# A change to a kernel

A Trainium2 kernel in raw Bass. Each change is traced through the code before it is run; then its result is given, and at the end why.

## The inputs

From the reference program:

~~~python
D_MODEL = 1024
BATCH = 1
SEQ = 256
DEPTH = 1
MLA_HEADS = 8
MLA_NOPE = 64
MLA_ROPE = 32
MLA_QK = MLA_NOPE + MLA_ROPE
MLA_V = 64
MLA_W = MLA_HEADS * MLA_V
MLA_Q_RANK = 256
MLA_KV_RANK = 128
ROPE_THETA = 10000.0
Q_BLOCK = 128
RWKV_HEADS = 8
RWKV_N = 64
RWKV_W = RWKV_HEADS * RWKV_N
DECAY_LORA = 64
AAA_LORA = 64
GATE_LORA = 128
MIX_W = MLA_W + RWKV_W
MLA_IN = MLA_Q_RANK + MLA_KV_RANK + MLA_ROPE
RWKV_IN = 3 * RWKV_W + DECAY_LORA + AAA_LORA + GATE_LORA
IN_W = MLA_IN + RWKV_IN
N_GROUPS = 4
EXPERTS_PER_GROUP = 8
N_EXPERTS = N_GROUPS * EXPERTS_PER_GROUP
TOP_K = 2
D_EXPERT = 256
NORM_EPS = 1e-6
LNX_EPS = 64e-5
DEPTH_2 = 2
D_PLE = 256
D_POOL = 512
D_CONV = D_MODEL - D_POOL
POOL_WINDOWS = (2, 4, 8, 16)
N_POOL_GROUPS = len(POOL_WINDOWS)
POOL_GROUP_DIM = D_POOL // N_POOL_GROUPS
CONV_WIDTH = 31
D_IN_PROJ = D_POOL + 2 * D_CONV
D_FF_DENSE = 2816
N_EXPERTS_2 = 8
D_FF_EXPERT = 3584
N_DENSE = (DEPTH_2 + 1) // 2
N_MOE = DEPTH_2 // 2
LN_EPS = 1e-5
def setup_inputs(seed=0):
    out = dict(first_inputs(seed))
    for name, value in second_inputs(seed + 1).items():
        if name != "x":
            out[name + "_2"] = value
    return out
def setup_inputs(seed=0):
    import zlib
    import numpy as np
    out = dict(_drawn_inputs(seed))
    spreads = {}
    factors = {'g_cq': 39.512,
     'rw_k_k': 44.671,
     'rw_k_a': 3.895,
     'rw_lnx_g': 7.944,
     'rw_lnx_b': 34.814,
     'b_group': 39.959,
     'b_expert': 22.173,
     'pool_scale_2': 5.848,
     'conv_b_2': 6.229,
     'conv_ln_g_2': 21.887,
     'conv_ln_b_2': 24.998,
     'g_kn': 16.512,
     'g_ckv': 3.293,
     'g_qn': 3.153,
     'g_mla_out': 6.902,
     'g_ffn': 4.526}
    for name, (base, spread) in spreads.items():
        noise = np.random.default_rng([zlib.crc32(name.encode()), seed]).standard_normal(out[name].shape)
        drawn = base * np.exp(spread * noise) if base else spread * noise
        out[name] = __import__('jax').numpy.asarray(drawn.astype(out[name].dtype))
    for name, factor in factors.items():
        out[name] = (out[name] * factor).astype(out[name].dtype)
    return out
~~~

## The kernel

This version passes the check below. Parts that the changes do not touch are left out, as marked.

~~~python
from contextlib import ExitStack
import numpy as np
import concourse.bass as bass
from concourse import mybir
F32 = mybir.dt.float32
I32 = mybir.dt.int32
U32 = mybir.dt.uint32
ALU = mybir.AluOpType
ACT = mybir.ActivationFunctionType
AX_X = mybir.AxisListType.X
RMAX = bass.bass_isa.ReduceOp.max
P = 128
D = 1024
S = 256
TT = S // P
KD = D // P
# ... lines 17 to 33 left out
IN_W = C_W + NF * P
# ... lines 35 to 60 left out
RUN_F = 1792
RUN_PIECE = RUN_F
RUN_BLOCK = RUN_F // 4
RUN_C = RUN_F // P
RUN_PLACES = 18
RING_RUNS = 16
# ... lines 67 to 70 left out
        self.sem = sem
        self.value = {name: n + 1 for n, name in enumerate(names)}
        self.raised = 0
    def raise_by(self, instruction, name):
        self.raised += 1
        assert self.value[name] == self.raised, (name, self.raised)
        instruction.then_inc(self.sem, 1)
# ... lines 78 to 82 left out
        for at, i in enumerate((1, 2, 3, 7, 6, 4, 5)):
# ... lines 84 to 113 left out
STEPS = {
# ... lines 115 to 161 left out
    "block2_pe": [
        "xT mix 0 0", "xT mix 0 2", "xT mix 0 1", "xT mix 0 3", "taps 0", "conv in 0 0", "conv in 0 1", "conv in 0 2",
        "conv 3 0", "pool 0", "conv sum 0", "conv squares 0", "mix 0", "xT ffn 0 0", "xT ffn 0 1", "xT ffn 0 2",
        "xT ffn 0 3", "pT 0", "xT ple 0 0", "xT ple 0 1",
# ... lines 166 to 172 stand in the diff
        "gate 0 3", "pool in 0", "conv 3 0", "squares 0", "conv std 0", "silu 0", "conv out 0", "ln1 std 0 0",
        "xT ffn 0 0", "xT ffn 0 1", "ln1 std 0 1", "xT ffn 0 2", "xT ffn 0 3", "pT 0", "ln2 std 0 0", "xT ple 0 0", "xT ple 0 1", "ln2 std 0 1", "xT ple 0 2", "xT ple 0 3", "ple gate 0 0 0",
        "ple gate 0 0 1", "ple gate 0 1 0", "ple gate 0 1 1", "xT mix 1 0", "xT mix 1 1", "xT mix 1 2", "xT mix 1 3", "gate 1 0", "gate 1 1", "gate 1 2",
# ... lines 176 to 190 stand in the diff
    "dense_dve": dense_dve_steps(),
}
def build(nc, x, positions, g_mix, w_in, g_cq, w_uq, g_ckv, w_uk, w_uv, g_qn, g_kn, g_mla_out, rw_mu, rw_w0, rw_w2,
# ... lines 194 to 197 left out
    with ExitStack() as ctx:
        def sb(name, shape, dtype=F32):
            return ctx.enter_context(nc.sbuf_tensor(name, shape, dtype))
        def sem(name):
            return ctx.enter_context(nc.semaphore(name))
        def steps(name):
            return Steps(sem(name), STEPS[name])
        ring = sb("ring", [P, PLACES * PLACE])
        x_sb = sb("x_sb", [P, TT, D])
        xn = sb("xn", [P, TT, D])
        xT = sb("xT", [P, KD, S])
# ... lines 209 to 212 left out
        before = sb("before", [P, P])
# ... lines 214 to 225 left out
        ps = ctx.enter_context(nc.psum_tensor("ps", [P, 8, 512], F32))
# ... lines 227 to 250 left out
        w_in_sb = cut(ring, 0, KD, IN_W)
# ... lines 252 to 309 left out
        ss_mla, sd_mla, rd_mla = tiny(2), tiny(2), tiny(2)
# ... lines 311 to 317 stand in the diff
        consts = steps("consts")
# ... lines 319 to 328 left out
        x_ga, x_sc, x_scT = cut(work, 0, TT, 2, P), cut(work, 512, TT, 2, P), cut(work, 1024, 2, TT, P)
        x_mid = [cut(work, 1536 + 1792 * i, 1792) for i in range(3)]
        x_y = [cut(work, 6912 + D * i, D) for i in range(2)]
# ... lines 332 to 344 left out
        diffs, w2 = rt(2, 5), rt(2, 2)
        gp = rt(2)
        comb8, mask8 = rt(2, 8), rt(2, 8)
        comb, mask, slot = rt(2, E1), rt(2, E1), rt(2, E1)
        over, over8 = rt(1), rt(8)
# ... lines 350 to 375 left out
        lnp = cut(work, 10040, 4, D)
# ... lines 377 to 383 left out
        gate_s = cut(work, 0, TT, D)
# ... lines 385 to 398 left out
        stats = cut(small, 300, TT, 2, 6)
        mv = cut(small, 324, TT, 2)
        rstd = cut(small, 328, TT)
        ld_rtr, ld_conv, ld_pool, ld_lnp, ld_p = sem("ld_rtr"), sem("ld_conv"), sem("ld_pool"), sem("ld_lnp"), sem("ld_p")
        m1 = {k: steps(f"moe1_{k}") for k in ("pe", "act", "dve")}
        piece1 = [sem(f"piece1_{i}") for i in range(HALVES)]
        ahead1 = [sem(f"ahead1_{i}") for i in range(AHEAD)]
        used1 = sem("used1")
        q_sel, q_gath, q_xg, q_scT, q_silu, q_hid, q_hT, q_hTs, q_yg, q_scat, q_add, q_turn = (
            sem("q_" + n) for n in ("sel", "gathered", "xg", "scT", "silu", "hidden", "hT", "hTs", "yg", "scattered", "added",
                                    "turned"))
        landed = [sem(f"landed_{n}") for n in range(PLACES)]
        used = sem("used")
        bl = {k: steps(f"block2_{k}") for k in ("pe", "act", "dve")}
        dn = {k: steps(f"dense_{k}") for k in ("pe", "act", "dve")}
        e_sel, e_gath, e_xg, e_scT, e_turn, e_silu, e_hid, e_hT, e_hTs, e_yg, e_scat, e_add = (
            sem("e_" + n) for n in ("sel", "gathered", "xg", "scT", "turned", "silu", "hidden", "hT", "hTs", "yg", "scattered", "added"))
# ... lines 416 to 422 stand in the diff
        last_cut = [sem(f"last_cut_{n}") for n in range(2)]
        more_done1, more_done2, more_added1 = sem("more_done1"), sem("more_done2"), sem("more_added1")
# ... lines 425 to 431 stand in the diff
            return (4, 6, 2, 4, 5, 2, 7)[i]
# ... lines 433 to 444 left out
        DOWN = [4] * 5 + [2]
# ... lines 446 to 479 left out
        MIX = [("conv", 0), ("conv", 1), ("in", 0), ("pw", 0), ("out", 0), ("out", 1)]
# ... lines 481 to 487 left out
        MOE0 = MIX1 + len(MIX)
        def read(n):
            return used, n + 1
        def read_moe(what, u):
            return MOE0 + N_EATEN - E2 * len(MOE) + MOE.index((what, u)) + 1
        RUNS = ((0,), (1, 2), (3,), (4, 5), (6, 7))
        TEAMS = ((0, 1), (2, 3), (4,))
        RANKS = (0, 3, 4, 1, 5, 6, 2, 7)
        CAPS = (CAP2, SMALL, SMALL, CAP2, SMALL, SMALL, 96, 32)
# ... lines 497 to 503 stand in the diff
                out.append((m, at, CAPS[m]))
# ... lines 505 to 530 left out
        EATEN = pieces_in_order()
        EATEN_AT = {v: i for i, v in enumerate(EATEN)}
# ... lines 533 to 545 left out
        EARLY_PAIR = tuple((m, "w1", 0, 6) for m in RUNS[1])
        SENT = [PAIRS_FIRST[i] for i in FIRST_SENT] + [EARLY_PAIR]
# ... lines 548 to 558 stand in the diff
        for i, pair in enumerate(SENT):
            old = (None, None)
            if pair == EARLY_PAIR:
# ... lines 562 to 564 left out
            else:
                old = next(p for p in to_reuse if reuses(PLACE_OF[p[0]], pair))
                to_reuse.remove(old)
                at = PLACE_OF[old[0]]
            for h, v in enumerate(pair):
                PLACE_OF[v] = at + h
# ... lines 571 to 577 stand in the diff
        PLE_PIECES = [v for v in EATEN if PLACE_OF[v] < RING_RUNS and last_in[PLACE_OF[v]] == v][:2 + KD]
        def run_place(i, n=1):
            if i < RING_RUNS:
                return cut(ring, RUN_PIECE * i, n * RUN_PIECE)
            if i >= SPARE_RUN:
                return (x_y_flat[:, 0:RUN_PIECE], x_flat[:, 0:RUN_PIECE], x_mid[1], x_mid[2])[i - SPARE_RUN]
            return cut(lnp.rearrange("p n d -> p (n d)"), RUN_PIECE * (i - RING_RUNS), n * RUN_PIECE)
        def ple_chunk(i):
            return run_place(PLACE_OF[PLE_PIECES[i]])[:, 0:D]
# ... lines 587 to 597 left out
        def piece_landed(v):
            return run_landed[LANDED[v][0]], LANDED[v][1]
        def eaten(r, what, u):
            return used, MOE0 + EATEN_AT[RUNS[r][-1], what, u, KD - 1] + 1
# ... lines 602 to 605 left out
        def fourth(r, u, b):
            return 4 * RUN_AT[r, u] + b + 1
# ... lines 608 to 641 left out
        def _(sp):
            for t in range(TT):
# ... lines 644 to 650 stand in the diff
            wo_rows = w_o[0].rearrange("(k p) n -> p k n", p=P)
            sp.wait_ge(*pe_f("feat 5"))
# ... lines 653 to 722 left out
            def piece(n, src, slot_free=True):
# ... lines 724 to 729 left out
                dst = place(n)
                dst = dst[:, 0:int(np.prod(src.shape[1:]))]
                if len(src.shape) == 3:
                    dst = dst.rearrange("p (a b) -> p a b", a=src.shape[1])
# ... lines 734 to 758 left out
            def ple_pieces(l, n0):
                w_g = ple_gate_w_2[l].rearrange("(k p) n -> p k n", p=P)
# ... lines 761 to 775 left out
            def expert_piece(n, at, what, u):
                dst = place(n)
                if what == "w2":
                    src = exp_w2_2[0][at, u * 512:(u + 1) * 512, :].rearrange("a (j p c) n -> p (a j) (c n)", j=2, p=P)
                    dst = dst.rearrange("p (j n) -> p j n", j=2)
                else:
                    src = (exp_w1_2 if what == "w1" else exp_w3_2)[0][at]
                    src = src.rearrange("a (k p) f -> p (a k) f", p=P)[:, :, u * 512:(u + 1) * 512]
                    dst = chunked(dst, 512)
                sp.dma_start(dst, src).then_inc(landed[(n + 1) % PLACES], 16)
            def ranked(at):
                return bass.ds(sp.value_load(at, min_val=0, max_val=E2 - 1), 1)
            def run_rows_piece(v, at):
# ... lines 789 to 791 left out
                sp.dma_start(run_place(PLACE_OF[v]), src[:, k, u * RUN_F:(u + 1) * RUN_F]).then_inc(piece_landed(v)[0], 16)
            def run_down_pair(pair, at):
                m, what, u, a = pair[0]
                src = exp_w2_2[0][at, u * RUN_F:(u + 1) * RUN_F, :].rearrange("a (p c) n -> p (a c n)", p=P)
                for v in pair:
                    sp.wait_ge(*run_free(v))
                sp.dma_start(run_place(PLACE_OF[pair[0]], 2), src[:, RUN_PIECE * a:RUN_PIECE * (a + 2)]).then_inc(
                    piece_landed(pair[0])[0], 16)
# ... lines 800 to 814 stand in the diff
                        last_pieces(which)
                elif pair[0][1] == "w2":
                    run_down_pair(pair, which[pair[0][0]])
# ... lines 818 to 822 left out
            sp.wait_ge(*bl["dve"]("over"))
            for team in TEAMS:
                members = [m for r in team for m in RUNS[r]]
                which = {0: slice(0, 1)} if 0 in members else {}
# ... lines 827 to 834 left out
            with sp.If(extra2 > 0):
                sp.wait_ge(used, MOE0 + N_EATEN)
                with sp.Fori(E2, E2 + EXTRA) as e:
                    at = ranked(order_i[0:1, bass.ds(e - E2, 1)])
                    for i, (what, u) in enumerate(MOE):
                        n = MOE0 + i
                        sp.wait_ge(used, e * len(MOE) + (n - PLACES + 1 + N_EATEN - E2 * len(MOE)))
                        expert_piece(n, at, what, u)
                sp.wait_ge(more_done2, 1)
            w_g = ple_gate_w_2[1].rearrange("(k p) n -> p k n", p=P)
            w_p = ple_w_2[1].rearrange("(k p) n -> p k n", p=P)
            for i, v in enumerate(PLE_PIECES):
                sp.wait_ge(used, MOE0 + EATEN_AT[v] + 1)
# ... lines 848 to 860 stand in the diff
            def link(ins):
                count[0] += 1
                ins.then_inc(pool_step, 1)
                pool.wait_ge(pool_step, count[0])
# ... lines 865 to 966 left out
        def _(act):
            count = [0]
            def link(ins):
                count[0] += 1
                ins.then_inc(act_step, 1)
                act.wait_ge(act_step, count[0])
# ... lines 973 to 1059 left out
            def sigmoids(to, bank, rows_of, name):
                act.wait_ge(*pe_f(f"low rank {name}"))
                for j in range(J):
                    b = ROWS[rows_of] + j
                    ins = act.activation(to[:, j, :], ps[:, bank + j // 2, (j % 2) * S:(j % 2 + 1) * S], ACT.Sigmoid,
                                         bias=cols[:, b:b + 1])
# ... lines 1066 to 1180 left out
            def mixer_act(l):
# ... lines 1182 to 1211 left out
                for t in range(TT):
                    act.wait_ge(*bd(f"ln1 var {l} {t}"))
# ... lines 1214 to 1216 left out
            def last_tail_act():
                for t in range(TT):
                    act.wait_ge(*bd(f"ln2 var 1 {t}"))
                    ba.raise_by(act.activation(rstd[:, t:t + 1], rstd[:, t:t + 1], ACT.Sqrt), f"ln2 std 1 {t}")
                    for g in range(2):
# ... lines 1222 to 1232 stand in the diff
                    ba.raise_by(act.activation(rstd[:, t:t + 1], rstd[:, t:t + 1], ACT.Sqrt), f"ln2 std 0 {t}")
                    for g in range(2):
                        turned_half("ple 0", 2 * t + g, 6 + g)
                for t in range(TT):
                    for n in range(2):
                        act.wait_ge(*(read(PLE0 + 2) if (t, n) == (1, 1) else bp(f"ple gate 0 {t} {n}")))
# ... lines 1239 to 1260 left out
            act.wait_ge(*bd("diffs"))
            ba.raise_by(act.activation(diffs, diffs, ACT.Exp), "exp")
            def team_act(g):
                team, last = TEAMS[g], g == len(TEAMS) - 1
                for u in range(NU):
# ... lines 1266 to 1271 stand in the diff
                        for b in range(4):
# ... lines 1273 to 1288 stand in the diff
                it = e + E2
                for u in range(UNITS):
                    b = u % 2
                    act.wait_ge(used, it * len(MOE) + read_moe("w1", u))
# ... lines 1293 to 1295 left out
                    if u == 2:
                        act.wait_ge(e_turn, e + 1)
                        act.activation(sc_T, ps[:, 6, 0:2 * P].rearrange("p (t n) -> p t n", t=TT), ACT.Copy).then_inc(e_scT, 1)
                act.wait_ge(used, it * len(MOE) + read_moe("w2", UNITS - 1))
                act.activation(yg.rearrange("p (b n) -> p b n", b=2), ps[:, 4:6, :], ACT.Copy).then_inc(e_yg, 1)
# ... lines 1301 to 1308 left out
        def _(pe):
# ... lines 1310 to 1322 left out
            def early_features(k):
                for i in range(EARLY):
                    for u in range(2):
                        f0 = C_W + (2 * i + u) * P
                        ins = mm(ps[:, 4 + 2 * i + u, 0:S], w_in_sb[:, k, f0:f0 + P], xT[:, k, :], start=(k == 0), stop=(k == KD - 1))
# ... lines 1328 to 1334 stand in the diff
                    if k == KD - 1:
# ... lines 1336 to 1782 left out
            def mixer_pe(l, n0):
# ... lines 1784 to 1869 left out
                ins.then_inc(used, 1)
# ... lines 1871 to 1873 left out
                for t in range(TT):
# ... lines 1875 to 1878 left out
                    else:
                        ins.then_inc(used, 2)
            def last_ple_pe():
# ... lines 1882 to 1901 stand in the diff
                pe.wait_ge(*ba("pT 0"))
                pe.wait_ge(*dd("u4 w2"))
                for t in range(TT):
                    for n in range(2):
                        for k in range(2):
                            ins = mm(ps[:, 2 * t + n, :], pT_last[:, k, t * P:(t + 1) * P], wp[:, k, n * 512:(n + 1) * 512],
                                     start=(k == 0), stop=(k == 1))
                            if (t, n, k) == (0, 0, 0):
                                ins.then_inc(used, 1)
                ins.then_inc(used, 1)
# ... lines 1912 to 1914 left out
                def gate(t, n):
                    for k in range(KD):
                        ins = mm(ps[:, 4 + 2 * t + n, :], xT[:, k, t * P:(t + 1) * P], wg[k // 4][:, k % 4, n * 512:(n + 1) * 512],
                                 start=(k == 0), stop=(k == KD - 1))
                    if (t, n) == (1, 1):
                        ins.then_inc(used, 2)
                    else:
                        bp.raise_by(ins, f"ple gate 0 {t} {n}")
# ... lines 1923 to 1988 left out
            def down_part(j):
# ... lines 1990 to 1994 left out
                last = j == len(DOWN) - 1
                def part(i, left, right):
# ... lines 1997 to 2065 left out
            def rows_piece(r, what, u, k):
# ... lines 2067 to 2071 left out
                for b in range(4):
                    if k == 0:
                        bank_free(r, what, u, b)
                    for m, at, width in tiles_of(r):
                        kw = {} if width == P else {"tile_position": (0, at)}
# ... lines 2077 to 2093 left out
            def run_turned(r, u):
# ... lines 2095 to 2097 left out
                for b in range(4):
# ... lines 2099 to 2104 left out
                    if b == 3 and u == NU - 1:
                        pe.wait_ge(run_sel, selected(r))
                        if r != team[0]:
                            pe.wait_ge(run_scT, r)
# ... lines 2109 to 2111 left out
            def down_piece(r, u, a):
                g = team_of(r)
                bank, turned = 4 + 2 * side_of(r), mid_buffers(r, u)[1]
                if g > 0 and (u, a) == (0, 0):
                    pe.wait_ge(run_add, 2 * (g - 1) + side_of(r) + 1)
                w = {}
# ... lines 2118 to 2138 stand in the diff
                pe.wait_ge(run_scT, team[-1] + 1)
                pe.wait_ge(run_y, team[-1] + 1)
                for t in range(TT):
# ... lines 2142 to 2145 left out
                    ins.then_inc(run_scat, 1)
            def spread_ln_row(n):
                if n == 0:
                    pe.wait_ge(ld_ln_rows, 16 * 2)
                    pe.wait_ge(*ba("pT 1"))
                else:
                    pe.wait_ge(ln_copied, 2)
                one = slice(64 * n, 64 * n + 1)
                for h in range(2):
                    ins = mm(ps[:, 6 + h, :], ones[one, :], x_y[1][one, h * 512:(h + 1) * 512], start=True, stop=True)
                ins.then_inc(ln_spread, 1)
            def team_pe(g):
                team, last = TEAMS[g], g == len(TEAMS) - 1
                for u in range(NU):
                    for r in team:
                        if u == 0:
                            pe.wait_ge(*((run_xg, r + 1) if r else (first_xg, 1)))
                        for k in range(KD):
# ... lines 2164 to 2169 stand in the diff
                            team_scatter(g - 1)
                    for r in team:
                        for k in range(KD):
                            rows_piece(r, "w3", u, k)
                    for r in team:
                        if r != team[0] and u == NU - 1 and not last:
                            pe.wait_ge(run_xg, TEAMS[g + 1][-1] + 1)
                        run_turned(r, u)
                        for a in range(KD):
                            if r == team[0] and u == NU - 1 and not last and a == 4:
                                pe.wait_ge(run_hTs, fourth(r, u, 3))
                                pe.wait_ge(run_scT, r + 1)
# ... lines 2182 to 2189 stand in the diff
                        for k in range(2):
# ... lines 2191 to 2208 stand in the diff
                        for k in range(2):
                            ins = mm(ps[:, PLE_AT[t][n], :], pT_last[:, k, t * P:(t + 1) * P], ple_chunk(k)[:, n * 512:(n + 1) * 512],
# ... lines 2211 to 2275 left out
            pe.wait_ge(*bd("over"))
            extra2 = pe.value_load(over_i[0:1, 0:1], min_val=0, max_val=S // CAP2 - 1)
            for g in range(1, len(TEAMS)):
# ... lines 2279 to 2285 stand in the diff
                with pe.Fori(0, EXTRA) as e:
                    expert_pe(e)
# ... lines 2288 to 2296 left out
        def _(dve):
# ... lines 2298 to 2300 left out
            def link(ins):
                count[0] += 1
                ins.then_inc(dve_step, 1)
                dve.wait_ge(dve_step, count[0])
            def mark(stage, ins, name):
                stage.raise_by(ins, name)
                dve.wait_ge(*stage(name))
# ... lines 2308 to 2501 left out
            first, second = slice(0, N), slice(N, P)
# ... lines 2503 to 2711 left out
            for g, w in enumerate(WINDOWS):
                link(ts(rc[:, g, :], iota[:, 0:16], 1.0, float(w), ALU.add, ALU.min))
# ... lines 2714 to 2722 stand in the diff
                if t == 0:
                    if (l, which) == (1, "ln2"):
                        dve.wait_ge(ln_copied, 4)
                    else:
                        dve.wait_ge(ld_lnp, 16 * (6 if l == 1 else 4))
                link(stt(x_t, x_t, mv[:, t, 0:1], lnp[:, gain, :], ALU.subtract, ALU.mult))
                dve.wait_ge(*ba(f"{which} std {l} {t}"))
                link(rec(rstd[:, t:t + 1], rstd[:, t:t + 1]))
                mark(bd, stt(x_t, x_t, rstd[:, t:t + 1], lnp[:, gain + 1, :], ALU.mult, ALU.add), f"{which} {l} {t}")
# ... lines 2732 to 2969 left out
            def team_add(g, t, banks):
                n_add = 2 * g + t
                dve.wait_ge(run_scat, n_add + 1)
                if n_add:
                    dve.wait_ge(run_add, n_add)
                x_t, kept = (v[:, t, :].rearrange("p (b n) -> p b n", b=2) for v in (x_sb, xn))
                to_add = ps[:, banks[0]:banks[1] + 1, :]
                if g == 0:
                    stt(x_t, kept, ALPHA, to_add, ALU.mult, ALU.add).then_inc(run_add, 1)
                else:
                    dve.tensor_tensor(x_t, x_t, to_add, ALU.add).then_inc(run_add, 1)
            ADDED = 2 * len(TEAMS)
# ... lines 2982 to 3033 left out
            dve.wait_ge(*ba("x kept 1"))
# ... lines 3035 to 3045 stand in the diff
                dve.wait_ge(e_sel_w, n)
# ... lines 3047 to 3054 left out
            def expert_dve(e):
                it, n9 = e + E2, e + 1
                k_next = bass.ds(dve.snap(e + 1), 1)
                for u in range(UNITS):
                    b = u % 2
                    dve.wait_ge(used, it * len(MOE) + read_moe("w3", u))
# ... lines 3061 to 3074 left out
            with dve.If(extra2 > 0):
                dve.wait_ge(run_add, ADDED)
                dve.tensor_tensor(slot_of[:, :, 0:E2], slot_of[:, :, 0:E2], spread(cap_of, 1, TT), ALU.subtract).then_inc(e_shift, 1)
                dve.wait_ge(e_shift, 1)
                dve.tensor_scalar(slot_of[:, :, E2:EXTRA], slot_of[:, :, TWICE:TWICE + 1], -float(CAP2), None, ALU.add).then_inc(e_shift, 1)
                dve.wait_ge(e_shift, 2)
                dve.memset(sc_T, 0.0).then_inc(e_scT, 1)
                dve.memset(yg, 0.0).then_inc(e_yg, 1)
                select(slice(0, 1), 1)
                take_x(1)
                with dve.Fori(0, EXTRA) as e:
                    expert_dve(e)
# ... lines 3087 to 3104 stand in the diff
          "pool_scale_2", "conv_w_2", "conv_b_2", "conv_ln_g_2", "conv_ln_b_2", "conv_pw_2", "w_out_2", "ln1_g_2", "ln1_b_2",
          "dense_w1_2", "dense_w3_2", "dense_w2_2", "router_w_2", "exp_w1_2", "exp_w3_2", "exp_w2_2", "ln2_g_2", "ln2_b_2",
# ... lines 3107 to 3120 left out
~~~

## The check

Each version is built for the chip and then run in the instruction-level simulator with its race detector on. The run must end, and the outputs must be finite and agree with the reference within bounds. A version can fail by a data race, a semaphore race, a deadlock, NaN or inf, wrong values, a read of memory that it has not written, or a refusal by the build. The simulator fills memory that was never written with NaN and refuses most reads of bytes that still belong to an earlier tile.

## Change 1, to the kernel above

~~~diff
--- before.py
+++ after.py
@@ -166,7 +166,7 @@
         "ple gate 0 0 0", "xT ple 0 2", "xT ple 0 3", "ple gate 0 0 1", "ple gate 0 1 0", "xT mix 1 0", "xT mix 1 1", "xT mix 1 2", "xT mix 1 3", "taps 1",
         "conv in 1 0", "conv in 1 1", "conv in 1 2", "conv 3 1", "pool 1", "conv sum 1", "conv squares 1", "mix 1",
         "xT ffn 1 0", "xT ffn 1 1", "xT ffn 1 2", "xT ffn 1 3", "logits", "places", "pT 1", "ple 1", "xT ple 1 0",
-        "xT ple 1 1", "ple gate 1 0 0", "xT ple 1 2", "xT ple 1 3", "ple gate 1 0 1", "ple gate 1 1 0", "ple gate 1 1 1",
+        "xT ple 1 1", "ple gate 1 0", "xT ple 1 2", "xT ple 1 3", *(f"ple gate 1 {i}" for i in range(1, 5)),
     ],
     "block2_act": [
         "xT mix 0 0", "xT mix 0 2", "xT mix 0 1", "xT mix 0 3", "gate 0 0", "gate 0 1", "gate 0 2",
@@ -176,15 +176,14 @@
         "gate 1 3", "pool in 1", "conv 3 1", "squares 1", "conv std 1", "silu 1", "conv out 1",
         "ln1 std 1 0", "xT ffn 1 0", "xT ffn 1 1", "ln1 std 1 1", "xT ffn 1 2", "xT ffn 1 3", "x kept 0", "x kept 1",
         "exp", "pT 1", "ln2 std 1 0", "xT ple 1 0", "xT ple 1 1", "ln2 std 1 1", "xT ple 1 2", "xT ple 1 3",
-        "ple gate 1 0 0", "ple gate 1 0 1", "ple gate 1 1 0", "ple gate 1 1 1",
+        *(f"ple gate 1 {i}" for i in range(5)),
     ],
     "block2_dve": [
         "pads 0", "taps 0", "conv in 0 0", "conv in 0 1", "conv in 0 2", "conv in 0 3", "conv 0", "pooled 0",
         "pool out 0", "centred 0", "conv var 0", "conv normed 0", "ln1 var 0 0", "ln1 0 0", "ln1 var 0 1", "ln1 0 1", "ln2 var 0 0", "ln2 0 0", "ln2 var 0 1",
         "ln2 0 1", "x 0 0 0", "x 0 0 1", "x 0 1 0", "x 0 1 1", "pads 1", "taps 1", "conv in 1 0", "conv in 1 1", "conv in 1 2", "conv in 1 3",
         "conv 1", "pooled 1", "pool out 1", "centred 1", "conv var 1", "conv normed 1", "ln1 var 1 0", "ln1 1 0", "ln1 var 1 1",
-        "ln1 1 1", "mask", "over", "diffs", "ln2 var 1 0", "ln2 1 0", "ln2 var 1 1", "ln2 1 1", "x 1 0 0",
-        "x 1 0 1", "x 1 1 0", "x 1 1 1",
+        "ln1 1 1", "mask", "over", "diffs", "ln2 var 1 0", "ln2 1 0", "ln2 var 1 1", "ln2 1 1", *(f"x 1 {i}" for i in range(5)),
     ],
     "dense_pe": dense_pe_steps(),
     "dense_act": dense_act_steps(),
@@ -311,7 +310,7 @@
         bonus, d_end = tiny(2, H), tiny(J, NCH)
         mean, var = tiny(16), tiny(16)
         ld_x, ld_rows, ld_front, ld_gain = sem("ld_x"), sem("ld_rows"), sem("ld_front"), sem("ld_gain")
-        ld_win = [sem(f"ld_win_{k}") for k in range(KD)]
+        ld_chunk = [sem(f"ld_chunk_of_w_in_then_last_gate_{k}") for k in range(KD)]
         ld_uq, ld_woa, ld_wob = sem("ld_uq"), sem("ld_woa"), sem("ld_wob")
         out_written, gate_ready = sem("out_written"), sem("gate_ready")
         pool_step, act_step, dve_step = sem("pool_step"), sem("act_step"), sem("dve_step")
@@ -416,7 +415,7 @@
         run_rows, run_silu, run_hid, run_hTd, run_hTs, run_sel_w, run_sel, run_gath, run_xg, run_scT, run_y, run_scat, run_add = (
             sem("run_" + n) for n in ("rows", "silu", "hidden", "hT", "hTs", "sel_w", "sel", "gathered", "xg", "scT", "y",
                                       "scattered", "added"))
-        last_y = sem("last_y")
+        last_y, left_scat, left_add = sem("last_y"), sem("left_scattered"), sem("left_added")
         ld_ln_rows, ln_spread, ln_copied = sem("ld_ln_rows"), sem("ln_spread"), sem("ln_copied")
         first_gath, first_xg = sem("first_gathered"), sem("first_xg")
         run_landed = [sem(f"run_landed_{n}") for n in range(EARLY_RUN + 2)]
@@ -425,7 +424,7 @@
         q_y_left, q_yg_left, q_scat_left, q_add_left = (
             sem("q_" + n + "_left") for n in ("y", "yg", "scattered", "added"))
         q_sel_w, q_shift, e_sel_w, e_shift = sem("q_sel_w"), sem("q_shift"), sem("e_sel_w"), sem("e_shift")
-        ld_gate_w, ld_ple_w = sem("ld_gate_w"), sem("ld_ple_w")
+        ld_ple_w = sem("ld_ple_w")
         ld_shift = [sem(f"ld_shift_{jj}") for jj in range(2)]
         EARLY = 2
         def feat_bank(i):
@@ -497,7 +496,9 @@
         TWICE = RANKS.index(2)
         EXTRA = E2 + 1
         NU = F2 // RUN_F
-        SCATTER_AT, GATE_AT, PLE_AT = ((6, 7), (4, 5)), ((6, 7), (4, 5)), ((0, 1), (2, 3))
+        LAST_PARTS = ((0, 0, 0, 512), (0, 1, 0, 512), (1, 0, 0, 512), (1, 1, 0, 256), (1, 1, 256, 512))
+        PART_AT = (6, 7, 4, 5, 6)
+        SCATTER_AT, PLE_AT = ((6, 7), (4, 5)), ((0, 1), (2, 3))
         def slots_of_run(r):
             at, out = 0, []
             for m in RUNS[r]:
@@ -548,11 +549,27 @@
         N_FIRST = len(SENT)
         SENT += [p for p in PAIRS if p not in SENT]
         LAST = [(m, "w2", NU - 1, a) for a in range(KD - 4, KD) for m in RUNS[-1]]
-        LAST_CUT = 3 * RUN_F // 7
+        LAST_CUT = 5 * RUN_F // 7
+        def last_segments(a):
+            n, second = (a - KD + 4) // 2, (a - KD) % 2
+            base = 512 * n
+            if second:
+                return [(0, 10, base + 256, 256), (256, 11, base, 512), (768, 12, base, 512), (1280, 13, base, 512)]
+            return [(0, 7, base, 512), (512, 8, base, 512), (1024, 9, base, 512), (1536, 10, base, 256)]
+        def segments(r, u, a):
+            if (RUNS[r][0], "w2", u, a) in LAST:
+                return last_segments(a)
+            at0, out = RUN_PIECE * a, []
+            while at0 < RUN_PIECE * (a + 1):
+                c, n0 = at0 // D, at0 % D
+                n = min(512 - n0 % 512, RUN_PIECE * (a + 1) - at0)
+                out.append((at0 - RUN_PIECE * a, c, n0, n))
+                at0 += n
+            return out
         def reuses(at, pair):
             if at == SPARE_RUN:
                 return pair[0][1] != "w2" and pair[0][0] in [m for r in TEAMS[0] for m in RUNS[r]]
-            return at != RING_RUNS or pair[0][0] not in RUNS[-1] or pair[0][1:3] != ("w2", NU - 1)
+            return at != RING_RUNS or pair[0][0] not in RUNS[-1] or pair[0][2] != NU - 1
         PLACE_OF, BEFORE, LANDED = {}, {}, {}
         raised = [0] * (EARLY_RUN + 2)
         to_reuse = [p for p in PAIRS if p != EARLY_PAIR]
@@ -571,7 +588,7 @@
                 BEFORE[v] = old[h]
                 whole = v[1] == "w2" and v not in LAST
                 if h == 0 or not whole:
-                    raised[at + h] += 16
+                    raised[at + h] += 32 if v in LAST else 16
                 LANDED[v] = (at if whole else at + h, raised[at if whole else at + h])
         N_EATEN = len(EATEN)
         last_in = {PLACE_OF[v]: v for v in EATEN}
@@ -644,7 +661,7 @@
                 sp.dma_start(x_sb[:, t, :], x[0, t * P:(t + 1) * P, :]).then_inc(ld_x, 16)
             sp.dma_start(gcol[:, 0, :], g_mix[0].rearrange("(p k) -> p k", k=KD)).then_inc(ld_gain, 16)
             for k in range(KD):
-                sp.dma_start(w_in_sb[:, k, :], w_in[0].rearrange("(p k) n -> p k n", k=KD)[:, k, :]).then_inc(ld_win[k], 16)
+                sp.dma_start(w_in_sb[:, k, :], w_in[0].rearrange("(p k) n -> p k n", k=KD)[:, k, :]).then_inc(ld_chunk[k], 16)
             sp.dma_start(w_uq_sb, w_uq[0].rearrange("(k p) h d -> p k (h d)", p=P)).then_inc(ld_uq, 16)
             sp.dma_start(w_uk_sb, w_uk[0].rearrange("p h d -> p (h d)")).then_inc(ld_uq, 16)
             sp.dma_start(w_uv_sb, w_uv[0].rearrange("p h d -> p (h d)")).then_inc(ld_uq, 16)
@@ -800,15 +817,24 @@
             def last_pieces(which):
                 for v in LAST:
                     m, what, u, a = v
-                    src = exp_w2_2[0][which[m], u * RUN_F:(u + 1) * RUN_F, :].rearrange("a (p c) n -> p (a c n)", p=P)
-                    cut_at = LAST_CUT if a == KD - 1 else RUN_PIECE
+                    src = exp_w2_2[0][which[m], u * RUN_F:(u + 1) * RUN_F, :].rearrange("a (p c) n -> p (a c) n", p=P)
+                    dst = run_place(PLACE_OF[v])
+                    n, second = (a - KD + 4) // 2, (a - KD) % 2
+                    base = 512 * n
                     sp.wait_ge(*run_free(v))
-                    sp.dma_start(run_place(PLACE_OF[v])[:, 0:cut_at], src[:, RUN_PIECE * a:RUN_PIECE * a + cut_at]).then_inc(
-                        piece_landed(v)[0], 16)
+                    if second:
+                        end = LAST_CUT if a == KD - 1 else RUN_PIECE
+                        sp.dma_start(dst[:, 0:256], src[:, 10, base + 256:base + 512]).then_inc(piece_landed(v)[0], 16)
+                        sp.dma_start(dst[:, 256:end].rearrange("p (c n) -> p c n", n=512),
+                                     src[:, 11:11 + (end - 256) // 512, base:base + 512]).then_inc(piece_landed(v)[0], 16)
+                    else:
+                        sp.dma_start(dst[:, 0:1536].rearrange("p (c n) -> p c n", n=512), src[:, 7:10, base:base + 512]).then_inc(
+                            piece_landed(v)[0], 16)
+                        sp.dma_start(dst[:, 1536:], src[:, 10, base:base + 256]).then_inc(piece_landed(v)[0], 16)
                 for m, what, u, a in LAST[-2:]:
-                    src = exp_w2_2[0][which[m], u * RUN_F:(u + 1) * RUN_F, :].rearrange("a (p c) n -> p (a c n)", p=P)
-                    sp.dma_start(run_place(PLACE_OF[m, what, u, a])[:, LAST_CUT:],
-                                 src[:, RUN_PIECE * a + LAST_CUT:RUN_PIECE * (a + 1)]).then_inc(last_cut[RUNS[-1].index(m)], 16)
+                    src = exp_w2_2[0][which[m], u * RUN_F:(u + 1) * RUN_F, :].rearrange("a (p c) n -> p (a c) n", p=P)
+                    sp.dma_start(run_place(PLACE_OF[m, what, u, a])[:, LAST_CUT:], src[:, 13, 512:]).then_inc(
+                        last_cut[RUNS[-1].index(m)], 16)
             def run_pair(pair, which):
                 if pair[0] in LAST:
                     if pair[0] == LAST[0]:
@@ -848,13 +874,12 @@
                 if i < 2:
                     sp.dma_start(ple_chunk(i), w_p[:, i, :]).then_inc(ld_ple_w, 16)
                 else:
-                    sp.dma_start(ple_chunk(i), w_g[:, i - 2, :]).then_inc(ld_gate_w, 16)
-            for t in range(TT):
-                for n in range(2):
-                    half = slice(n * 512, (n + 1) * 512)
-                    sp.wait_ge(*bl["dve"](f"x 1 {t} {n}"))
-                    sp.dma_start(out[0, t * P:(t + 1) * P, half], x_sb[:, t, half]).then_inc(out_written, 16)
-            sp.wait_ge(out_written, 16 * 2 * TT)
+                    sp.dma_start(ple_chunk(i), w_g[:, i - 2, :]).then_inc(ld_chunk[i - 2], 16)
+            for part, (t, n, n0, n1) in enumerate(LAST_PARTS):
+                half = slice(n * 512 + n0, n * 512 + n1)
+                sp.wait_ge(*bl["dve"](f"x 1 {part}"))
+                sp.dma_start(out[0, t * P:(t + 1) * P, half], x_sb[:, t, half]).then_inc(out_written, 16)
+            sp.wait_ge(out_written, 16 * len(LAST_PARTS))
         @block.gpsimd
         def _(pool):
             count = [0]
@@ -1222,11 +1247,10 @@
                         act.wait_ge(*bp(f"xT ple 1 {2 * t + g}"))
                         ba.raise_by(act.activation(xT[:, 4 * g:4 * g + 4, t * P:(t + 1) * P],
                                                    ps[:, 4 + g, :].rearrange("p (k t) -> p k t", k=4), ACT.Copy), f"xT ple 1 {2 * t + g}")
-                for t in range(TT):
-                    for n in range(2):
-                        act.wait_ge(*bp(f"ple gate 1 {t} {n}"))
-                        ba.raise_by(act.activation(gate_s[:, t, n * 512:(n + 1) * 512], ps[:, GATE_AT[t][n], :], ACT.Sigmoid),
-                                    f"ple gate 1 {t} {n}")
+                for part, (t, n, n0, n1) in enumerate(LAST_PARTS):
+                    act.wait_ge(*bp(f"ple gate 1 {part}"))
+                    ba.raise_by(act.activation(gate_s[:, t, n * 512 + n0:n * 512 + n1], ps[:, PART_AT[part], n0:n1], ACT.Sigmoid),
+                                f"ple gate 1 {part}")
             def tail_act():
                 for t in range(TT):
                     act.wait_ge(*bd(f"ln2 var 0 {t}"))
@@ -1266,6 +1290,10 @@
                     if last and u == NU - 1:
                         act.wait_ge(*bp("pT 1"))
                         ba.raise_by(act.activation(pT_last, ps[:, 7, :].rearrange("p (k t) -> p k t", k=2), ACT.Copy), "pT 1")
+                    for n in range(2) if last and u == NU - 1 else ():
+                        act.wait_ge(ln_spread, n + 1)
+                        for h in range(2):
+                            act.activation(lnp[:, 2 + n, h * 512:(h + 1) * 512], ps[:, 6 + h, :], ACT.Copy).then_inc(ln_copied, 1)
                     for r in team:
                         if r == team[0] and RUN_AT[r, u] > 0:
                             act.wait_ge(run_hid, 4 * RUN_AT[r, u])
@@ -1273,16 +1301,15 @@
                             act.wait_ge(*block_done(r, "w1", u, b))
                             act.activation(mid_buffers(r, u)[0][:, b * RUN_BLOCK:(b + 1) * RUN_BLOCK], ps[:, b, 0:RUN_BLOCK],
                                            ACT.Silu).then_inc(run_silu, 1)
-                    for n in range(2) if last and u == NU - 1 else ():
-                        act.wait_ge(ln_spread, n + 1)
-                        for h in range(2):
-                            act.activation(lnp[:, 2 + n, h * 512:(h + 1) * 512], ps[:, 6 + h, :], ACT.Copy).then_inc(ln_copied, 1)
                     for r in team if u == NU - 1 else ():
-                        act.wait_ge(*eaten(r, "w2", u))
                         s = side_of(r)
                         if last:
-                            act.activation(x_y[s][:, 0:512], ps[:, 4 + 2 * s, :], ACT.Copy).then_inc(run_y, 1)
+                            act.wait_ge(used, MOE0 + EATEN_AT[RUNS[r][-1], "w2", u, KD - 3] + 1)
+                            act.activation(x_y[s][:, 0:512], ps[:, 4, :], ACT.Copy).then_inc(run_y, 1)
+                            act.wait_ge(*eaten(r, "w2", u))
+                            act.activation(x_y[s][:, 512:], ps[:, 5, :], ACT.Copy).then_inc(last_y, 1)
                         else:
+                            act.wait_ge(*eaten(r, "w2", u))
                             act.activation(x_y[s].rearrange("p (b n) -> p b n", b=2), ps[:, 4 + 2 * s:6 + 2 * s, :],
                                            ACT.Copy).then_inc(run_y, 1)
             def expert_act(e):
@@ -1328,7 +1355,7 @@
                     if k == KD - 1:
                         pe_f.raise_by(ins, f"feat {i}")
             for k in range(KD):
-                pe.wait_ge(ld_win[k], 16)
+                pe.wait_ge(ld_chunk[k], 16)
                 pe.wait_ge(*dve_f(f"xT {k}"))
                 for t in range(TT):
                     ins = mm(ps[:, t, 0:C_W], xT[:, k, t * P:(t + 1) * P], w_in_sb[:, k, 0:C_W], start=(k == 0), stop=(k == KD - 1))
@@ -1882,20 +1909,24 @@
                 pe.wait_ge(ld_ple_w, 16 * 2)
                 pe.wait_ge(*ba("pT 1"))
                 bp.raise_by(ple_products(), "ple 1")
-                def gate(t, n):
+                def gate(part):
+                    t, n, n0, n1 = LAST_PARTS[part]
+                    if part == 4:
+                        pe.wait_ge(*ba("ple gate 1 0"))
                     for k in range(KD):
-                        ins = mm(ps[:, GATE_AT[t][n], :], xT[:, k, t * P:(t + 1) * P], ple_chunk(2 + k)[:, n * 512:(n + 1) * 512],
+                        if part == 0:
+                            pe.wait_ge(ld_chunk[k], 32)
+                        ins = mm(ps[:, PART_AT[part], n0:n1], xT[:, k, t * P:(t + 1) * P], ple_chunk(2 + k)[:, n * 512 + n0:n * 512 + n1],
                                  start=(k == 0), stop=(k == KD - 1))
-                    bp.raise_by(ins, f"ple gate 1 {t} {n}")
+                    bp.raise_by(ins, f"ple gate 1 {part}")
                 turn_tile(x_sb, bp, "xT ple 1", 0, [bd("ln2 1 0")], 4)
-                pe.wait_ge(ld_gate_w, 16 * KD)
                 pe.wait_ge(*ba("xT ple 1 1"))
-                gate(0, 0)
+                gate(0)
                 turn_tile(x_sb, bp, "xT ple 1", 1, [bd("ln2 1 1")], 4)
-                gate(0, 1)
+                gate(1)
                 pe.wait_ge(*ba("xT ple 1 3"))
-                gate(1, 0)
-                gate(1, 1)
+                for part in range(2, len(LAST_PARTS)):
+                    gate(part)
             def ple_pe(n0):
                 has(n0)
                 wp = place(n0)[:, 0:2 * D].rearrange("p (k n) -> p k n", k=2)
@@ -2118,21 +2149,16 @@
                 for m in RUNS[r]:
                     pe.wait_ge(*piece_landed((m, "w2", u, a)))
                     w[m] = run_place(PLACE_OF[m, "w2", u, a])
-                at0, end = RUN_PIECE * a, RUN_PIECE * (a + 1)
-                while at0 < end:
-                    c, n0 = at0 // D, at0 % D
-                    n = min(512 - n0 % 512, end - at0)
-                    if n0 == 0 and c % 4 == 0:
-                        pe.wait_ge(run_hTs, fourth(r, u, c // 4))
-                    if (RUNS[r][0], "w2", u, a) == LAST[-2] and at0 == RUN_PIECE * a + LAST_CUT:
+                for at0, c, n0, n in segments(r, u, a):
+                    if at0 == 0 or n0 == 0 and c % 4 == 0:
+                        pe.wait_ge(run_hTs, fourth(r, u, 3 if (RUNS[r][0], "w2", u, a) in LAST else c // 4))
+                    if (RUNS[r][0], "w2", u, a) == LAST[-2] and at0 == LAST_CUT:
                         for landed_rest in last_cut:
                             pe.wait_ge(landed_rest, 16)
                     for m, at, width in tiles_of(r):
                         kw = {} if width == P else {"tile_position": (0, at)}
                         ins = mm(ps[at:at + width, bank + n0 // 512, n0 % 512:n0 % 512 + n], turned[:, c * P + at:c * P + at + width],
-                                 w[m][:, at0 - RUN_PIECE * a:at0 - RUN_PIECE * a + n],
-                                 start=(u == 0 and c == 0), stop=(u == NU - 1 and c == RUN_C - 1), **kw)
-                    at0 += n
+                                 w[m][:, at0:at0 + n], start=(u == 0 and c == 0), stop=(u == NU - 1 and c == RUN_C - 1), **kw)
                 ins.then_inc(used, len(RUNS[r]))
             def team_scatter(g):
                 team = TEAMS[g]
@@ -2164,6 +2190,8 @@
                             if (r, u, k) == (0, 0, 4):
                                 pe.wait_ge(run_xg, 1)
                             rows_piece(r, "w1", u, k)
+                            if last and u == NU - 1 and k in (2, 5):
+                                spread_ln_row(k // 3)
                             if (r, u, k) == (0, 0, 5):
                                 run_gather(1, 6)
                         if u == 0 and r == team[0] and g > 0:
@@ -2182,8 +2210,8 @@
                                 for s, r_next in enumerate(TEAMS[g + 1]):
                                     run_gather(r_next, 2 * s)
                             down_piece(r, u, a)
-                            if last and u == NU - 1 and a in (0, 3):
-                                spread_ln_row(a // 3)
+                            if last and u == NU - 1 and a == KD - 2:
+                                last_scatter(0)
                     if last and u == 0:
                         pe.wait_ge(ld_p, 16 * TT * 2)
                         pe.wait_ge(run_add, 2 * g)
@@ -2191,18 +2219,17 @@
                             for t in range(TT):
                                 ins = turn_(ps[:, 7, k * S + t * P:k * S + (t + 1) * P], p_sb[t][:, k * P:(k + 1) * P], ident[:, :])
                         bp.raise_by(ins, "pT 1")
-            def last_scatter():
+            def last_scatter(n):
                 r = TEAMS[-1][0]
-                pe.wait_ge(run_scT, r + 1)
-                pe.wait_ge(ln_copied, 4)
-                pe.wait_ge(run_y, r + 1)
-                for n in range(2):
-                    if n == 1:
-                        pe.wait_ge(last_y, 1)
-                    for t in range(TT):
-                        ins = mm(ps[:, SCATTER_AT[t][n], :], x_scT[:, 0, t, :], x_y[0][:, n * 512:(n + 1) * 512], start=True, stop=True)
-                        if n == 1:
-                            ins.then_inc(run_scat, 1)
+                if n == 0:
+                    pe.wait_ge(run_scT, r + 1)
+                    pe.wait_ge(ln_copied, 4)
+                    pe.wait_ge(run_y, r + 1)
+                else:
+                    pe.wait_ge(last_y, 1)
+                for t in range(TT):
+                    mm(ps[:, SCATTER_AT[t][n], :], x_scT[:, 0, t, :], x_y[0][:, n * 512:(n + 1) * 512], start=True,
+                       stop=True).then_inc(run_scat if n else left_scat, 1)
             def ple_products():
                 for t in range(TT):
                     for n in range(2):
@@ -2279,7 +2306,7 @@
                 if g == len(TEAMS) - 1:
                     no_overflow = pe.mark_branch_hint_location()
                 team_pe(g)
-            last_scatter()
+            last_scatter(1)
             pe.br_cond(extra2 < 1, "experts_done", "more_experts").branch_hint(no_overflow)
             with nc.body("more_experts", valid_engines=[pe.engine]):
                 gather(1)
@@ -2714,9 +2741,9 @@
             link(rec(rc, rc))
             link(red(quarter, ident[:, :].rearrange("p (b c) -> p c b", c=TILE), AX_X, ALU.add))
             mark(m1d, dve.memset(up[:, :, 0:16], 0.0), "done")
-            def layer_norm(l, which, gain, bias, t):
+            def layer_norm(l, which, gain, bias, t, stats_known=False):
                 x_t = x_sb[:, t, :]
-                for b in range(2):
+                for b in range(2) if not stats_known else ():
                     link(dve.bn_stats(stats[:, t, b, :], x_sb[:, t, b * 512:(b + 1) * 512]))
                 link(dve.bn_aggr(mv[:, t, :], stats[:, t].rearrange("p b n -> p (b n)")))
                 mark(bd, ts(rstd[:, t:t + 1], mv[:, t, 1:2], LN_EPS, None, ALU.add), f"{which} var {l} {t}")
@@ -3035,11 +3062,22 @@
             run_take(1, 6)
             for g in range(len(TEAMS)):
                 team_dve(g)
-            r = TEAMS[-1][0]
-            dve.wait_ge(*eaten(r, "w2", NU - 1))
-            dve.tensor_copy(x_y[0][:, 512:], ps[:, 5, :]).then_inc(last_y, 1)
+            def half_stats(t, b):
+                link(dve.bn_stats(stats[:, t, b, :], x_sb[:, t, b * 512:(b + 1) * 512]))
+            link(dve.memset(stats, 0.0))
+            dve.wait_ge(run_add, ADDED - TT)
             for t in range(TT):
-                team_add(len(TEAMS) - 1, t, sorted(SCATTER_AT[t]))
+                dve.wait_ge(left_scat, t + 1)
+                dve.tensor_tensor(x_sb[:, t, 0:512], x_sb[:, t, 0:512], ps[:, SCATTER_AT[t][0], :], ALU.add).then_inc(left_add, 1)
+            for t in range(TT):
+                dve.wait_ge(left_add, t + 1)
+                half_stats(t, 0)
+            for t in range(TT):
+                dve.wait_ge(run_scat, ADDED - TT + t + 1)
+                dve.tensor_tensor(x_sb[:, t, 512:], x_sb[:, t, 512:], ps[:, SCATTER_AT[t][1], :], ALU.add).then_inc(run_add, 1)
+                if t == 0:
+                    dve.wait_ge(run_add, ADDED - 1)
+                    half_stats(0, 1)
             def select(k, n):
                 dve.tensor_tensor(ga_sel, spread(iota[:, :], 1, TT), slot_of[:, :, k].to_broadcast([P, TT, P]),
                                   ALU.is_equal).then_inc(e_sel_w, 1)
@@ -3087,18 +3125,22 @@
                 for t in range(TT):
                     add_y(EXTRA + 1, t)
                 dve.wait_ge(e_add, 2 * (EXTRA + 1))
+                for t in range(TT):
+                    for b in range(2):
+                        dve.bn_stats(stats[:, t, b, :], x_sb[:, t, b * 512:(b + 1) * 512]).then_inc(e_shift, 1)
+                dve.wait_ge(e_shift, 2 + 2 * TT)
             dve.wait_ge(run_add, ADDED)
-            link(dve.memset(stats, 0.0))
             for t in range(TT):
-                layer_norm(1, "ln2", 2, 3, t)
+                if t > 0:
+                    half_stats(t, 1)
+                layer_norm(1, "ln2", 2, 3, t, True)
             dve.wait_ge(*bp("ple 1"))
-            for t in range(TT):
-                for n in range(2):
-                    half = slice(n * 512, (n + 1) * 512)
-                    dve.wait_ge(*ba(f"ple gate 1 {t} {n}"))
-                    g_t = gate_s[:, t, half]
-                    link(tt(g_t, g_t, ps[:, PLE_AT[t][n], :], ALU.mult))
-                    mark(bd, tt(x_sb[:, t, half], x_sb[:, t, half], g_t, ALU.add), f"x 1 {t} {n}")
+            for part, (t, n, n0, n1) in enumerate(LAST_PARTS):
+                half = slice(n * 512 + n0, n * 512 + n1)
+                dve.wait_ge(*ba(f"ple gate 1 {part}"))
+                g_t = gate_s[:, t, half]
+                link(tt(g_t, g_t, ps[:, PLE_AT[t][n], n0:n1], ALU.mult))
+                mark(bd, tt(x_sb[:, t, half], x_sb[:, t, half], g_t, ALU.add), f"x 1 {part}")
 INPUTS = ["x", "positions", "g_mix", "w_in", "g_cq", "w_uq", "g_ckv", "w_uk", "w_uv", "g_qn", "g_kn", "g_mla_out", "rw_mu",
           "rw_w0", "rw_w2", "rw_a0", "rw_a2", "rw_g2", "rw_k_k", "rw_k_a", "rw_r_k", "rw_lnx_g", "rw_lnx_b", "w_o", "g_ffn",
           "w_group", "b_group", "w_expert", "b_expert", "w_gate", "w_up", "w_down", "p_2", "w_in_2", "pool_w_2",
~~~

### Trace

1. Hunks in order.
- Step tables: "ple gate 1" and "x 1" go from four names to five.
- `ld_win` becomes `ld_chunk`; `left_scat` and `left_add` are new; `ld_gate_w` goes.
- `LAST_PARTS` and `PART_AT` replace `GATE_AT`.
- `LAST_CUT`, `last_segments` and `segments` are set, `reuses` is narrowed, and `raised` grows by 32 for LAST pieces.
- `last_pieces` loads by column halves.
- The gate weights increment `ld_chunk`; the output leaves in five DMAs.
- ACT gets five gates, earlier `lnp` copies, and both halves of `x_y[0]`.
- PE gets `gate(part)`, a new `down_piece` loop, earlier `spread_ln_row`, and `last_scatter` split in two.
- DVE gets split adds and statistics computed before the branch.

2. Do the last pieces cover the remaining weights? RUN_PIECE is 1792, RUN_C is 14, KD is 8. Pieces a=0..3 cover 7168 elements, which is rows c=0..6. For a=4: n=0, c=7,8,9 at columns 0:512 and c=10 at 0:256, 1792 in all. For a=5: `(a - KD) % 2` is 1, so c=10 at 256:512 and c=11,12,13 at 0:512. a=6 and a=7 repeat this at base 512. Every (c, column) of c=7..13 occurs once.

3. Do the DMAs match these segments? First kind: `dst[:, 0:1536]` takes `src[:, 7:10, base:base+512]` and `dst[:, 1536:]` takes 256 of c=10. Second kind: 256 of c=10, then `dst[:, 256:end]`. LAST_CUT is 1280, so at a=7 two rows, c=11 and 12, arrive, and the remainder is `src[:, 13, 512:]` into 1280:1792. The PE test `at0 == LAST_CUT` fires at offset 256+512+512 = 1280, the c=13 segment, and waits for both `last_cut` semaphores. At a=5 the end is 1792 and three rows arrive.

4. Can a wait pass with only one of the two DMAs landed? `raised` adds 32 and LANDED holds that total, so PE waits for both full increments. Per the Trainium skill's DMA page only the full count means all data has landed, and the full sum is what is waited for. An earlier count on the same place precedes `run_free(v)`.

5. Accumulation flags. `start=(u == 0 and c == 0)` does not fall in LAST (u=1). Bank 4 receives c=7..13 in a=4,5, bank 5 in a=6,7. `n0 // 512` gives bank+1 for bases 512 and 768, and `n0 % 512 + n` never passes 512. The operand wait takes `fourth(r, u, 3)` at offset 0 for LAST, enough for c=13. For ordinary pieces the `c // 4` wait is at least as often as before, and the turned blocks are all issued before `down_piece`.

6. Early read of bank 4. ACT waits for `EATEN_AT[RUNS[r][-1], "w2", u, KD - 3] + 1`, that is a=5 of member 7, then reads bank 4. PE meanwhile writes bank 5. No bank is shared. `run_y` reaches 5 = r+1. After the whole w2, ACT copies bank 5 and raises `last_y` once; the DVE copy that raised it is gone, so the count stays one.

7. `last_scatter(0)` after a=6: t=0 writes bank 6, t=1 writes bank 4. Does `start=True` in bank 4 hurt the open group in bank 5? The PSUM page of the Trainium skill says the clear covers only the bank written, so bank 5 keeps its bits. Bank 4 was drained by `run_y`, bank 6 by `ln_copied` 4. `last_scatter(1)` uses banks 7 and 5 after `last_y`, which closes bank 5. Deadlock? ACT's copy needs only a=5, already issued; the new wait on `run_scT` was already made before the scatter, and its producer is in lines left out.

8. DVE counts. `left_scat` reaches 1, 2; `run_scat` goes 4 to 6; DVE waits 1, 2, then 5, 6. `ADDED` is 6, so `ADDED - TT` is 4. Both left adds are in flight when `left_add >= 1` is waited for, but both come from the one in-order DVE queue, so the first is the one that completes first. `half_stats(0, 1)` follows `run_add >= 5`, the t=0 right add. `half_stats(1, 1)` follows `run_add >= 6`. All four statistics precede their `bn_aggr` through `link`. DVE reads banks 6 and 4 while PE is on 5 and 7.

9. The memset of `stats` now stands before the overflow branch. If another view shared those bytes the branch could suffer; the `tiny` allocator is left out. The branch recomputes all four statistics, raising `e_shift` from 2 to 6 = 2 + 2*TT.

10. Earlier `spread_ln_row` at k=2 and k=5 of the last w1, u=1. Banks 6 and 7: bank 7 is guarded by `ba("pT 1")`; the prior scatter by the `run_add` wait of 2*g before pT. The last run accumulates only in banks 4 and 5, and the team 0/1 accumulators use 4..7, which leaves row blocks in 0..3, as ACT's `ps[:, b, ...]` shows. PE waits `ln_copied` 2 before the second spread, and ACT now copies ahead of its silus, which would need k=7. With the old ACT order this would have locked; the moved loop closes it.

11. The destination `lnp[:, 2:4]` is floats 2048:4096, and run place 17 covers 1792:3584. Could a live weight sit there? `reuses` now bars place 16's pair for any pair of the last run with `pair[0][2] == NU - 1`, so w1, w3 and w2 of u=1 stay out. u=0 pieces were consumed by earlier PE instructions, and ACT waits on `ln_spread`. PLE chunks take only places below RING_RUNS. With the pair skipped, the other eight ring pairs still serve in order.

12. The source rows: `ld_ln_rows` 32 is waited for at k=2 now. Where that load is issued is left out; if it stood behind the last weight pieces in SP's queue, it could block. The printed lines do not show that.

13. Tail gates. `PART_AT` (6,7,4,5,6): tile 0 is turned into banks 4,5, gate 0 in 6, tile 1 in 4,5, gate 1 in 7, then gates 2 and 3 after `ba("xT ple 1 3")`. Gate 4 reuses bank 6 after `ba("ple gate 1 0")`, columns 256:512, while gate 3 fills bank 5 columns 0:256. ACT and DVE read exactly those columns; PLE banks 0..3 are separate. Raise order matches the table: gate 0, xT 2, xT 3, gates 1..4.

14. `ld_chunk[k]` reaches 16 for w_in, and 32 only after SP waited on late `used` values, so PE's first wait is long past. Gate 0 waits 32 for each k. `out_written` is 80 = 16*5. Semaphores grow by one net; the total cannot be formed from the printed lines.

15. No fault is found on the printed lines. The riskiest new access is the early write of `lnp[:, 2:4]` over run place 17, closed by `pair[0][2] != NU - 1` in `reuses`. Remaining doubt: the hidden issue point of the ln rows (deadlock) and the semaphore total. The forecast is that the version will pass.

Verdict before the run: it passes the check (chance of passing: 84 in 100).

### Result

The version passed the check. It also gave the right result on a Trainium2 chip.

## Why change 1 passed

A near version failed with a data race:

~~~text
PsumBankConflict: PSUM bank conflict (core 0): Activation READ(ps) and the earlier PE WRITE(ps) both use PSUM bank 5, partitions 0-31, and nothing orders them: the earlier instruction is PE instruction #5142 and engine Activation is only synchronized with PE instructions through #5134.
Prior Instruction I-9462 :  PE Matmult out=[dt.float32@ps_set+2816:[[4096, 128], [1, 256]]] in=[dt.float32@ring_set+25856:[[28672, 128], [1, 256]], dt.float32@xT_set+1920:[[2048, 128], [1, 128]]] start_tensor_calc=False stop_tensor_calc=True tile_size=(128, 128) tile_position=(0, 0)  update:S[block2_pe]++1
[cut]
~~~

From that version to this one:

~~~diff
--- before.py
+++ after.py
@@ -498,5 +498,6 @@
         NU = F2 // RUN_F
         LAST_PARTS = ((0, 0, 0, 512), (0, 1, 0, 512), (1, 0, 0, 512), (1, 1, 0, 256), (1, 1, 256, 512))
-        SCATTER_AT, GATE_AT, PLE_AT = ((6, 7), (4, 5)), ((6, 7), (4, 5)), ((0, 1), (2, 3))
+        PART_AT = (6, 7, 4, 5, 6)
+        SCATTER_AT, PLE_AT = ((6, 7), (4, 5)), ((0, 1), (2, 3))
         def slots_of_run(r):
             at, out = 0, []
@@ -1249,5 +1250,5 @@
                 for part, (t, n, n0, n1) in enumerate(LAST_PARTS):
                     act.wait_ge(*bp(f"ple gate 1 {part}"))
-                    ba.raise_by(act.activation(gate_s[:, t, n * 512 + n0:n * 512 + n1], ps[:, GATE_AT[t][n], n0:n1], ACT.Sigmoid),
+                    ba.raise_by(act.activation(gate_s[:, t, n * 512 + n0:n * 512 + n1], ps[:, PART_AT[part], n0:n1], ACT.Sigmoid),
                                 f"ple gate 1 {part}")
             def tail_act():
@@ -1911,8 +1912,10 @@
                 def gate(part):
                     t, n, n0, n1 = LAST_PARTS[part]
+                    if part == 4:
+                        pe.wait_ge(*ba("ple gate 1 0"))
                     for k in range(KD):
                         if part == 0:
                             pe.wait_ge(ld_chunk[k], 32)
-                        ins = mm(ps[:, GATE_AT[t][n], n0:n1], xT[:, k, t * P:(t + 1) * P], ple_chunk(2 + k)[:, n * 512 + n0:n * 512 + n1],
+                        ins = mm(ps[:, PART_AT[part], n0:n1], xT[:, k, t * P:(t + 1) * P], ple_chunk(2 + k)[:, n * 512 + n0:n * 512 + n1],
                                  start=(k == 0), stop=(k == KD - 1))
                     bp.raise_by(ins, f"ple gate 1 {part}")
~~~

The easiest place to break was the split last gate. Parts 3 and 4 of `LAST_PARTS` are `(1, 1, 0, 256)` and `(1, 1, 256, 512)`, and both belong to t=1, n=1. In the near version `GATE_AT[t][n]` put both in bank 5. PE went on to part 4 while nothing ordered it after ACT's Sigmoid read of part 3.

The message shows this. The PE write starts at `ps_set+2816` = 5*512 + 256, which is part 4's columns. It has `stop_tensor_calc=True`, so it is the k=7 matmul, #5142. ACT is synchronized only through #5134, eight instructions earlier, likely part 3's last matmul. The message does not name the ACT instruction; likely it is part 3's Sigmoid.

The deciding rule is the PSUM page's, and the message agrees: two engines may not use one bank and quadrant at once, even at disjoint columns.

Here `PART_AT = (6, 7, 4, 5, 6)` sends part 4 to bank 6, so ACT can read bank 5 freely. Bank 6 held part 0, and `pe.wait_ge(*ba("ple gate 1 0"))` holds PE until ACT has read it. PE and ACT both index with `PART_AT[part]`. `PLE_AT` keeps the products in banks 0 to 3.

The trace in hindsight. Step 13 decided it: it gives part 4 bank 6 and quotes the wait on "ple gate 1 0". It does not spell out the danger, ACT reading part 3 in bank 5 during part 4, and step 15 ranks the `lnp` write as riskier.

Step 8 is false in "DVE reads banks 6 and 4 while PE is on 5 and 7": once `left_scat` is 1, DVE may read bank 6 while PE writes bank 4 for t=1. No bank is shared, so the finding stands.

Steps 7, 9, 12 and 14 left points to lines not printed. The pass settles the ln-row load (no deadlock) and the semaphore total for this build; the separate chip run also gave the right result.

To carry over. When one PSUM bank's result is split into column parts so that a reader can start earlier, check that the next part's matmuls go to another bank, and that the bank's previous reader is waited for.
